# A change to a kernel

A Trainium2 kernel in raw Bass. Each change is traced through the code before it is run; then its result is given, and at the end why.

## The inputs

From the reference program:

~~~python
D_MODEL = 1024
BATCH = 1
SEQ = 256
DEPTH = 1
N_META = 16
EPS = 1e-6
BLOCK = 128
D_RNN = D_MODEL
RG_BLOCKS = 8
RG_BS = D_RNN // RG_BLOCKS
CONV_W = 4
RG_C = 8.0
MLA_HEADS = 16
Q_LORA = 384
KV_LORA = 256
QK_NOPE = 64
QK_ROPE = 32
V_DIM = 64
ROPE_BASE = 10000.0
PEER_HEADS = 8
PEER_NKEYS = 128
PEER_EXPERTS = PEER_NKEYS * PEER_NKEYS
PEER_QDIM = 256
PEER_TOPK = 16
IN_SIZES = (D_RNN, D_RNN, Q_LORA, KV_LORA, QK_ROPE, D_MODEL, D_MODEL)
IN_SPLITS = tuple(int(s) for s in np.cumsum(IN_SIZES)[:-1])
D_IN = int(sum(IN_SIZES))
DEPTH_2 = 2
N_A_LAYERS = DEPTH_2 // 2
N_B_LAYERS = DEPTH_2 - N_A_LAYERS
D_FF = ((8 * D_MODEL // 3) + 127) // 128 * 128
CONV_WIDTH = 31
HEAD_DIM = 128
N_HEADS = D_MODEL // HEAD_DIM
MOBA_BLOCK = 256
MOBA_TOPK = 3
Q_CHUNK = 32
RMS_EPS = 1e-6
LN_EPS = 1e-5
MACARON_WEIGHT = 0.5
NEG_INF = -1e30
_drawn_inputs = setup_inputs
def setup_inputs(seed=0):
    out = dict(first_inputs(seed))
    for name, value in second_inputs(seed + 1).items():
        if name != "x":
            out[name + "_2"] = value
    return out
def setup_inputs(seed=0):
    import zlib
    import numpy as np
    out = dict(_drawn_inputs(seed))
    spreads = {}
    factors = {'norm1_g': 3.36,
     'rg_ba': 8.0,
     'rg_bx': 6.246,
     'q_norm_g': 6.457,
     'kv_norm_g': 6.664,
     'final_g': 4.05,
     'ffn_norm_post_2': 3.606,
     'mix_norm_pre_2': 3.025,
     'mix_norm_post_2': 2.845,
     'conv_ln_b_2': 2.671,
     'kv_norm_2': 4.657,
     'norm2_g': 5.156,
     'conv_b_in_2': 4.89,
     'conv_b_dw_2': 3.556}
    for name, (base, spread) in spreads.items():
        noise = np.random.default_rng([zlib.crc32(name.encode()), seed]).standard_normal(out[name].shape)
        drawn = base * np.exp(spread * noise) if base else spread * noise
        out[name] = __import__('jax').numpy.asarray(drawn.astype(out[name].dtype))
    for name, factor in factors.items():
        out[name] = (out[name] * factor).astype(out[name].dtype)
    return out
~~~

## The kernel

This version passes the check below. Parts that the changes do not touch are left out, as marked.

~~~python
from contextlib import ExitStack
import numpy as np
import concourse.bass as bass
from concourse import mybir
F32 = mybir.dt.float32
F32R = mybir.dt.float32r
BF16 = mybir.dt.bfloat16
U32 = mybir.dt.uint32
ALU = mybir.AluOpType
ACT = mybir.ActivationFunctionType
AX = mybir.AxisListType.X
P = 128
D = 1024
DT = D // P
META = 16
SEQ = 256
T = META + SEQ
# ... lines 18 to 22 left out
PH, NK, TOPK = 8, 128, 16
FF = 2816
MT = FF // P
# ... lines 26 to 29 left out
RING = 3
AHEAD = 2
# ... lines 32 to 41 left out
STAGES = [("xr", 8), ("ckv", 2), ("kr", 1), ("cq", 3), ("gr", 8), ("grnn", 8), ("uq", 6), ("uk", 2),
# ... lines 43 to 45 left out
BASE = {}
_at = 0
for _name, _n in STAGES:
    BASE[_name] = _at
    _at += _n
NCHUNK = _at
COUNT = dict(STAGES)
LAG = 5
QO = []
# ... lines 55 to 57 left out
QO_AT = {_of: BASE["qo"] + _n for _n, _of in enumerate(QO)}
def build(nc, stream, vecs, rows_in, taps_in, rgw, h0_in, tokens_in, keys_in, rope_in, mask_in, dist_in, iota_in, ident_in,
          out):
    ctx = ExitStack()
    with ctx:
        def sb(name, shape, dt=F32):
            return ctx.enter_context(nc.sbuf_tensor(name, shape, dt))
        sems = {}
        def sem(name):
            if name not in sems:
                sems[name] = ctx.enter_context(nc.semaphore(name))
            return sems[name]
# ... lines 70 to 72 left out
        XH = sb("XH", [P, DT * T], F32R)
        XL = sb("XL", [P, DT * T], F32R)
# ... lines 75 to 88 left out
        out_ss, out_root, out_inv = tiny[:, 52:56], tiny[:, 56:58], tiny[:, 58:60]
        in_ss, in_root_, in_inv = tiny[:, 32:36], tiny[:, 36:38], tiny[:, 38:40]
        acc = [ctx.enter_context(nc.psum_tensor(f"acc{i}", [P, 512], F32)) for i in range(RING)]
        sums = ctx.enter_context(nc.psum_tensor("sums", [P, 512], F32))
        wide = ctx.enter_context(nc.psum_tensor("wide", [P, 4, 512], F32))
        def xt(x, n, nt=DT):
            return x[:, 0:nt * n].rearrange("p (t n) -> p t n", n=n)
        def ar(at, n, nt):
            return arena[:, at:at + nt * n].rearrange("p (t n) -> p t n", n=n)
        htok = res[:, :].rearrange("p (t n) -> p t n", n=D)
        rg = res[:, :].rearrange("p (g t n) -> p g t n", g=2, n=P)
        W = DT * T
# ... lines 101 to 125 left out
        XN = NK * SEQ - W
        assert o <= SQ
        sq = lambda n, nt=DT: ar(SQ, n, nt)
        xn = lambda n, nt=DT: ar(XN, n, nt)
# ... lines 130 to 164 left out
        parts_of = ar(XN, SEQ, 4)
        def doubled(n, g):
            at = 8448 + n * 2 * U if n < 4 else 11776
            return arena[:, at + g * U:at + (g + 1) * U]
        def conv_bank(q):
            return acc[(GO["cin"] + 16 + q) % RING]
# ... lines 171 to 177 stand in the diff
        rows_of = [zone[:, 0:D]] + [arena[:, at:at + D] for at in ROW_AT[1:]]
        bias = arena[:, 3072:3072 + D]
        bias_rest = arena[:, 26624:26624 + D]
        bias_parts = arena[:, 10752:11264].bitcast(BF16)
        pick = arena[:, 12352:12416].bitcast(BF16)
        iota = arena[:, pt_at:pt_at + NK]
# ... lines 184 to 190 left out
        def score_bank(h):
            return sums[:, :] if h == 0 else wide[:, h % 2, :]
# ... lines 193 to 214 left out
        def norm(name, src, nt, n, gain, goff, hi, lo):
            q = N()
            q.src, q.nt, q.n, q.gain, q.goff, q.hi, q.lo = src, nt, n, gain, goff, hi, lo
            q.tiles, q.index, q.splits = totals["tiles"], totals["norms"], totals["splits"]
# ... lines 219 to 224 left out
        def xsplit(name, nt, n, made=None, view=None):
            q = N()
            q.nt, q.n, q.splits = nt, n, totals["splits"]
            if made is None:
# ... lines 229 to 236 left out
        XHS, XLS = xt(XH, SEQ), xt(XL, SEQ)
# ... lines 238 to 247 left out
        ENDS = ["wout", "v", "ffn0", "cout", "ffn1", "ffn2", "qo", "ffn3"]
        WEIGHT = [1.0, 1.0, 0.5, 1.0, 0.5, 0.5, 1.0, 0.5]
        NEXT = ["n2", "pre0", "mixpre0", "pre1", "pre2", "kv2", "pre3", None]
        SPLIT = dict(n2=0, pre0=1, mixpre0=2, pre1=3, pre2=4, kv2=5, mixpre1=6, pre3=7)
        GAIN = dict(n2=("norm2", 0), pre0=("pre", 0), mixpre0=("mixpre", 0), pre1=("pre", 8), pre2=("pre", 16),
                    kv2=("kv2", 0), mixpre1=("mixpre", 8), pre3=("pre", 24))
        PIECES = [(0, 0), (0, 1), (1, 0), (1, 1)]
        NEW_ORDER = [(0, 0), (1, 0), (0, 1), (1, 1)]
        LN_ORDER = [("dw_joined", 2, 3), ("dw_joined", 4, 4), ("dw_joined", 6, 5), ("dw_joined", 8, 6),
                    ("dw_dve", 1, 0), ("dw_dve", 2, 1), ("dw_dve", 3, 2), ("dw_joined", 10, 7)]
        def piece(x, t, half):
            return x[:, t, half * 512:half * 512 + 512]
        def turned_into(k):
            return wide[:, (0, 2, 1, 3)[k // 2], (k % 2) * SEQ:(k % 2) * SEQ + SEQ]
        def gain_of(name):
            return lambda k: v_(GAIN[name][0], GAIN[name][1] + k)
        def rows_ready(B, r):
            if r < 3:
                return sem("rows"), 3 * B + r + 1
            return used, BASE[ENDS[B]] + COUNT[ENDS[B]]
        outputs_read = {"A": sem("read_by_act"), "V": sem("read_by_dve")}
        GO, EV, READ, OUTS, tally = {}, {}, {}, [], {"A": 0, "V": 0}
# ... lines 270 to 286 left out
        used, hi_done, lo_done = sem("chunk_used"), sem("w_hi"), sem("w_lo")
# ... lines 288 to 291 left out
        def _(sp):
            half = DT * T // 2
            for n in range(2):
                sp.dma_start(arena[:, n * half:(n + 1) * half], h0_in[:, n * half:(n + 1) * half]).then_inc(sem(f"tokens{n}"), 16)
# ... lines 296 to 298 left out
            for dst, src in [(ident[:, :], ident_in), (iota16[:, :], iota_in[:, 0:TOPK]), (iota, iota_in),
# ... lines 300 to 302 left out
                sp.dma_start(dst, src).then_inc(sem("consts"), 16)
# ... lines 304 to 314 left out
            for n, (t, half) in enumerate(NEW_ORDER):
                sp.wait_ge(sem("h_new"), 4 * 7 + n + 1)
                sp.dma_start(out[:, t * D + half * 512:t * D + half * 512 + 512],
                             piece(htok, t, half)).then_inc(sem("stored"), 16)
# ... lines 319 to 321 left out
        def _(act):
            def split(c, at=None):
                if at is None:
                    if c >= NCHUNK:
                        return
                    at, turns = c, c // RING + 1
                else:
                    turns = (at - c % RING) // RING + 1 if isinstance(at, int) else at
                act.wait_ge(landed[c % RING], 16 * turns)
                if c >= RING:
                    act.wait_ge(used, at - RING + 1)
                act.activation(whi[:, c % RING, :], raw[:, c % RING, :], ACT.Copy).then_inc(hi_done, 1)
            def split_loop(c, i, step):
                act.wait_ge(landed[c % RING], 16 * (c // RING + 1) + 16 * (step // RING) * i)
                act.wait_ge(used, c - RING + 1 + step * i)
                act.activation(whi[:, c % RING, :], raw[:, c % RING, :], ACT.Copy).then_inc(hi_done, 1)
            def do_norm(name, split_later=False, each=None):
                q = norms[name]
                for k in range(q.nt):
# ... lines 341 to 344 left out
                    act.activation(sq(q.n)[:, k, :], q.src[:, k, :], ACT.Square).then_inc(sem("squares"), 1)
# ... lines 346 to 348 left out
            def norm_root(name):
                q = norms[name]
                act.wait_ge(sem("sumsq"), q.index + 1)
                act.activation(rstd[:, 0:q.n], sums[:, 0:q.n], ACT.Sqrt, bias=epst[:, 0:1],
                               scale=1.0 / (P * q.nt)).then_inc(sem("rms"), 1)
            def preload(fn):
                at = 61 + [ACT.Sqrt, ACT.Silu, ACT.Sigmoid].index(fn)
                act.activation(tiny[:, at:at + 1], tiny[:, 60:61], fn)
            def bound(B):
                w2 = WEIGHT[B] ** -2
                for r, (t, half) in enumerate(PIECES):
                    if B < 2:
                        act.wait_ge(sem("summed"), 4 * B + r + 1)
                        src = piece(htok, t, half)
                    else:
                        act.wait_ge(*rows_ready(B, r))
                        src = wide[:, r, :]
                    act.activation(squares_of[:, r, :], src, ACT.Square,
                                   accum_out=out_ss[:, r:r + 1]).then_inc(sem("out_sq"), 1)
                    if half:
                        act.wait_ge(sem("out_sq"), 4 * B + r + 1)
# ... lines 370 to 376 left out
                gain = gain_of(name)
                for k in range(DT):
                    if k % 2 == 0:
                        act.wait_ge(sem("turned"), 4 * B + k // 2 + 1)
                    act.activation(XHS[:, k, :], turned_into(k), ACT.Copy, scale=gain(k)).then_inc(sem("in_hi"), 1)
                    if B > 0 and k % 4 == 3:
                        half = k // 4
# ... lines 384 to 387 left out
                if name == "kv2":
                    for p in range(4):
                        act.wait_ge(sem("in_lo"), DT * SPLIT["kv2"] + 2 * p + 2)
                        act.activation(HF[:, 2 * p:2 * p + 2, :].rearrange("p t n -> p (t n)"),
                                       wide[:, (0, 2, 1, 3)[p], :], ACT.Copy).then_inc(sem("kept"), 1)
            def in_root(B, then):
                act.wait_ge(sem("in_total"), B)
                act.activation(in_root_, in_ss[:, 0:2], ACT.Sqrt, bias=epst, scale=1.0 / D).then_inc(sem("in_rms"), 1)
                if then is not None:
                    preload(then)
# ... lines 398 to 411 left out
            def only_split(stage):
                for k in range(COUNT[stage]):
                    split(BASE[stage] + k + AHEAD)
# ... lines 415 to 489 left out
            def turned_probs(h):
# ... lines 491 to 494 left out
                act.activation(PT[0:META, h % 2, 512 + P:768], wide[0:META, 3, P:SEQ], ACT.Copy).then_inc(sem("a1pt"), 1)
            exps(0)
            act.wait_ge(used, BASE["uv"] + 2)
            act.activation(V1[:, 0, :], wide[:, 0:2, :], ACT.Copy).then_inc(sem("v1"), 1)
            for q in range(2):
                act.activation(V1[0:META, 2, q * 512:(q + 1) * 512], acc[uv_bank(q)][0:META, :], ACT.Copy).then_inc(sem("v1"), 1)
# ... lines 501 to 514 left out
            def attention2():
# ... lines 516 to 525 left out
                def turned_probs(h):
# ... lines 527 to 529 left out
                    act.activation(pt[:, h % 2, 0:512], acc[2][:, :], ACT.Copy).then_inc(sem("a2pt"), 1)
                def out_hi(h):
                    act.wait_ge(sem("a2pv"), h + 1)
                    if h >= 3:
                        act.wait_ge(used, QO_AT["o", h - 3] + 1)
# ... lines 535 to 571 left out
            def gelu(c, j, at, cnt):
                act.wait_ge(used, cnt)
# ... lines 574 to 600 left out
            def body(i, last=False):
                for u in range(6):
                    if last:
                        split(b + NK - 6 + u + AHEAD)
                    else:
                        split_loop(b + MIX + u + AHEAD, i, 6)
# ... lines 607 to 614 left out
            def coef_hi(j, at, cnt):
                if cnt is not None:
                    act.wait_ge(used, cnt)
# ... lines 618 to 624 left out
            preload(ACT.Sqrt)
            n = (NK - 3) // 6
            with act.Fori(0, n) as i:
                for u in range(1, 7):
                    split_loop(b + u + AHEAD, i, 6)
# ... lines 630 to 635 left out
            def ffn(f):
                b, mb = BASE[f"ffn{f}"], MT * f
                def silu(m, cnt):
                    act.wait_ge(sem("gate_scaled"), cnt)
                    act.activation(sgate[:, m % 2, :], sgate[:, m % 2, :], ACT.Silu).then_inc(sem("silu"), 1)
                def h_hi(m, cnt, at_used):
                    act.wait_ge(sem("h_full"), cnt)
# ... lines 643 to 656 stand in the diff
                    split_loop(c + 3, i, 6) if i is not None else split(c + 3)
                    if k == MT - 2:
                        preload(ACT.Sqrt)
                    h_hi(m, mb + m + 1 + jm, c + j)
                    split_loop(c + 4, i, 6) if i is not None else split(c + 4)
                step(0, None)
# ... lines 663 to 666 left out
                for k in range(2 * n + 1, MT - 1):
                    step(k, None)
                split(b + 3 * MT - 1 + 2)
# ... lines 670 to 672 left out
            in_root(2, ACT.Sigmoid)
            def double(k):
                n = DW_PE.index(k)
# ... lines 676 to 702 left out
            preload(ACT.Sqrt)
            act.wait_ge(sem("ln_var"), 1)
            act.activation(ln[:, 6:8], ln[:, 4:6], ACT.Sqrt, bias=tiny[:, 1:2]).then_inc(sem("ln_rms"), 1)
            preload(ACT.Silu)
            q = norms["conv"]
            for k in range(DT + 1):
                if k < DT:
                    act.wait_ge(sem("ln_x"), k + 1)
                    act.activation(xn(SEQ)[:, k, :], UC[:, k, :], ACT.Silu, bias=v_("ln_b", k),
# ... lines 712 to 715 left out
            preload(ACT.Sqrt)
            only_split("cout")
# ... lines 718 to 720 left out
            in_root(5, None)
# ... lines 722 to 724 left out
            def for_queries(k):
                act.wait_ge(sem("kept"), 4)
                act.wait_ge(used, BASE["v2"] + k + 1)
                act.activation(XHS[:, k, :], HF[:, k, :], ACT.Copy, scale=v_("mixpre", 8 + k)).then_inc(sem("in_hi"), 1)
# ... lines 729 to 734 left out
            for t in range(2):
                act.activation(V2[:, t, :], wide[:, 2 * t:2 * t + 2, :], ACT.Copy, scale=in_inv[:, t:t + 1]).then_inc(sem("v2"), 1)
# ... lines 737 to 740 left out
        def _(dve):
# ... lines 742 to 748 left out
            def split(c):
                if c >= NCHUNK:
                    return
                dve.wait_ge(hi_done, c + 1)
                V.tensor_tensor(wlo[:, c % RING, :], raw[:, c % RING, :], whi[:, c % RING, :].bitcast(F32),
                                ALU.subtract).then_inc(lo_done, 1)
            def split_loop(c, i, step):
                dve.wait_ge(hi_done, c + 1 + step * i)
                V.tensor_tensor(wlo[:, c % RING, :], raw[:, c % RING, :], whi[:, c % RING, :].bitcast(F32),
                                ALU.subtract).then_inc(lo_done, 1)
            def x_lo(name, one=None):
                q = norms[name]
                for k in range(q.nt) if one is None else (one,):
# ... lines 762 to 765 left out
                norm_x(name)
                x_lo(name)
            def norm_x(name):
                q = norms[name]
                dve.wait_ge(sem("rms"), q.index + 1)
                link(V.reciprocal(rstd[:, 0:q.n], rstd[:, 0:q.n]))
# ... lines 772 to 779 stand in the diff
                        .then_inc(sem("in_lo"), 1)
            def bound(B):
                w2 = WEIGHT[B] ** -2
                def add_rows(r):
                    t, half = PIECES[r]
                    dve.wait_ge(*rows_ready(B, r))
                    V.scalar_tensor_tensor(out=piece(htok, t, half), in0=wide[:, r, :], scalar=0.5 if B == 0 else 1.0,
                                           in1=piece(htok, t, half), op0=ALU.mult, op1=ALU.add).then_inc(sem("summed"), 1)
                def half_of(t):
                    dve.wait_ge(sem("out_sq"), 4 * B + 2 * t + 1)
                    V.tensor_scalar(out_ss[:, 2 * t:2 * t + 1], out_ss[:, 2 * t:2 * t + 1], w2 / D, w2 * EPS, ALU.mult,
                                    ALU.add).then_inc(sem("out_half"), 1)
# ... lines 792 to 834 stand in the diff
            def in_inverse(B):
                dve.wait_ge(sem("in_rms"), B)
                V.reciprocal(in_inv, in_root_).then_inc(sem("in_recip"), 1)
            def in_rstd(B):
                dve.wait_ge(sem("in_rb"), B)
                link(V.tensor_copy(rstd[:, 0:SEQ], sums[:, SEQ:2 * SEQ]))
            def only_split(stage):
                for k in range(COUNT[stage]):
                    split(BASE[stage] + k + AHEAD)
# ... lines 844 to 859 left out
            def conv4(k):
                dve.wait_ge(READ["xr"], EV["xr"] + k + 1)
                link(V.tensor_scalar(XC[:, k, :], XR[:, k, :], v_("conv_w", 24 + k), v_("conv_b", k), ALU.mult, ALU.add))
                for s in range(1, 4):
                    ins = V.scalar_tensor_tensor(out=XC[:, k, s:T], in0=XR[:, k, 0:T - s], scalar=v_("conv_w", 8 * (3 - s) + k),
                                                 in1=XC[:, k, s:T], op0=ALU.mult, op1=ALU.add)
# ... lines 866 to 881 left out
            V.tensor_tensor(KRT[64:96, :], KRT[64:96, :], KTMP[64:96, :], ALU.add).then_inc(sem("krt"), 1)
            only_split("cq")
# ... lines 884 to 922 left out
            def scan(k):
                V.tensor_tensor_scan(HR[:, k, :], XR[:, k, :], II[:, k, :], 0.0, ALU.mult, ALU.add).then_inc(sem("lru_done"), 1)
# ... lines 925 to 927 left out
            for n in range(16):
# ... lines 929 to 936 left out
                if n % 4 == 1:
                    dve.wait_ge(*OUTS[GO["uq"] + n])
                    for i in range(4):
                        V.tensor_tensor(Q1[64:96, n // 4 * 4 + i, :], qt[32 * i:32 * i + 32, 0, :], qt[32 * i:32 * i + 32, 1, :],
                                        ALU.add).then_inc(sem("q1"), 1)
# ... lines 942 to 950 left out
                    V.tensor_copy(K1[0:64, 2 * j + 1, :], m[64:128, 0:T]).then_inc(outputs_read["V"], 1)
            def scores(h):
                dve.wait_ge(sem("a1sc"), h + 1)
                for t in range(2):
# ... lines 955 to 958 left out
                    V.tensor_tensor(PR[:, s, 0:w], score_bank(h)[:, at:at + w], mask1[:, t, 0:w], ALU.add).then_inc(sem("a1sr"), 1)
# ... lines 960 to 977 left out
            V.tensor_copy(V1[:, 1, :].rearrange("p (a n) -> p a n", a=2), wide[:, 2:4, :]).then_inc(sem("v1_middle"), 1)
            b = BASE["gatt"]
            for p in range(18):
# ... lines 981 to 988 left out
                if p >= 9 and p <= 16:
# ... lines 990 to 992 left out
                    V.scalar_tensor_tensor(out=SG[:, k, :], in0=SG[:, k, :], scalar=1.0, in1=bank("wro", k)[:, 0:SEQ],
                                           op0=ALU.add, op1=ALU.mult).then_inc(READ["wro"], 1)
# ... lines 995 to 998 left out
            def attention2():
                pr = ar(12288, SEQ, 4)
                def masked(h):
# ... lines 1002 to 1004 left out
                    for t in range(2):
                        m = 2 * h + t
                        s, w = m % 4, KEYS["a2"][t]
                        V.scalar_tensor_tensor(out=pr[:, s, 0:w], in0=DIST[:, t, 0:w], scalar=float(2.0 ** (-(h + 1))),
                                               in1=acc[1][:, t * P:t * P + w], op0=ALU.mult, op1=ALU.add).then_inc(sem("a2sr"), 1)
# ... lines 1010 to 1024 left out
                for h in range(H2):
                    if h >= 1:
                        masked(h - 1)
                    split(QO_AT["q", h] + AHEAD)
                    dve.wait_ge(used, QO_AT["q", h] + 1)
                    V.scalar_tensor_tensor(out=Q2[:, h, :], in0=acc[0][:, 0:SEQ], scalar=SCALE2, in1=rstd[:, 0:SEQ],
# ... lines 1031 to 1033 left out
                    if h >= LAG:
                        split(QO_AT["o", h - LAG] + AHEAD)
                    if h >= 3:
                        out_lo(h - 3)
                masked(7)
                split(QO_AT["o", 3] + AHEAD)
                probs(7)
                out_lo(5)
                split(QO_AT["o", 4] + AHEAD)
                out_lo(6)
# ... lines 1044 to 1050 stand in the diff
            for k in range(DT):
                split(b + k + AHEAD)
                dve.wait_ge(used, b + k + 1)
                V.scalar_tensor_tensor(out=SA[:, k, :], in0=SA[:, k, :], scalar=1.0, in1=bank("wao", k)[:, 0:SEQ],
                                       op0=ALU.add, op1=ALU.mult).then_inc(READ["wao"], 1)
                dve.wait_ge(READ["wao"], EV["wao"] + k + 1)
                V.tensor_tensor(xn(SEQ)[:, k, :], SA[:, k, :], SG[:, k, :], ALU.add).then_inc(sem("x_full"), 1)
            x_lo("mixed")
            only_split("wout")
            bound(0)
            only_split("wq")
# ... lines 1062 to 1069 left out
            for t in range(2):
                for h in range(PH):
# ... lines 1072 to 1077 left out
                    link(V.tensor_tensor(cand.rearrange("p (a b) -> p a b", b=16),
                                         TV[:, m, :].unsqueeze(2).to_broadcast([P, 16, 16]),
                                         TV[:, m + 1, :].unsqueeze(1).to_broadcast([P, 16, 16]), ALU.add))
# ... lines 1081 to 1098 left out
            for t in range(2):
                for f, (sel, dst) in enumerate([(CAF, E1), (CBF, E2)]):
                    for h in (0, 4):
# ... lines 1102 to 1106 left out
                        link(V.tensor_reduce(dst[:, at:at + 64].rearrange("p (h k) -> p h k", h=4), eqb, AX, ALU.add))
# ... lines 1108 to 1154 left out
            def gate_group(m, g, chunks):
# ... lines 1156 to 1158 left out
                V.tensor_tensor(dst, dst, wide[:, m % 2, :].rearrange("p (a j) -> p j a", a=4),
# ... lines 1160 to 1167 left out
            def body(i, last=False):
                for u in range(6):
                    for m in GROUPS[u]:
                        if not (last and m == 7):
                            one_hots(m + 1, 8 * i + m + 1)
                        if m == GROUPS[u][0]:
# ... lines 1174 to 1176 left out
                            else:
                                split_loop(BASE["u"] + MIX + u + AHEAD, i, 6)
# ... lines 1179 to 1184 left out
            def coef_lo(j, at, cnt):
                dve.wait_ge(sem("coef_hi"), cnt)
# ... lines 1187 to 1195 left out
            with dve.Fori(0, n) as i:
                for u in range(1, 7):
                    split_loop(b + u + AHEAD, i, 6)
# ... lines 1199 to 1201 left out
                if j + 2 < NK:
                    coef_lo(j + 2, j + 2, j + 3)
            bound(1)
            def ffn(f):
                b, mb = BASE[f"ffn{f}"], MT * f
                def gate_scaled(m, g3, at_used):
# ... lines 1208 to 1235 stand in the diff
                    sp_(c + 4)
                step(0, None)
                n = 10 if f < 3 else 9
                with dve.Fori(0, n) as i:
                    step(1, i)
# ... lines 1241 to 1247 stand in the diff
            b = BASE["cin"]
            chained = {}
            def tap(k, s):
                if s == 0:
                    dve.wait_ge(READ["cin"], EV["cin"] + k + 1)
                    ins = V.tensor_scalar(UC[:, k, :], UP[:, k, 0:SEQ], v_("w_dw", k), v_("b_dw", k), ALU.mult, ALU.add)
                else:
                    dve.wait_ge(chain, chained[k])
                    ins = V.scalar_tensor_tensor(out=UC[:, k, :], in0=UP[:, k, s:s + SEQ], scalar=v_("w_dw", 8 * s + k),
                                                 in1=UC[:, k, :], op0=ALU.mult, op1=ALU.add)
# ... lines 1258 to 1263 left out
            def join(q):
# ... lines 1265 to 1267 left out
                V.scalar_tensor_tensor(out=UC[64 * g:64 * g + 64, DW_PE[n], :], in0=conv_bank(q)[0:64, 0:SEQ],
                                       scalar=vec[0:64, VEC["b_dw2"] + q:VEC["b_dw2"] + q + 1], in1=parts_of[0:64, q % 4, :],
                                       op0=ALU.add, op1=ALU.add).then_inc(sem("dw_joined"), 1)
            for k in range(16):
# ... lines 1272 to 1274 left out
                if k % 2:
# ... lines 1276 to 1283 left out
                    V.scalar_tensor_tensor(out=UP[:, j, TAPS - 1:], in0=hfull[:, j % 2, :],
                                           scalar=v_("b_in", j), in1=sgate[:, j % 2, :], op0=ALU.add,
# ... lines 1286 to 1304 left out
            dve.wait_ge(sem("ln_spread"), 1)
            for k in range(DT):
                link(V.tensor_tensor(UC[:, k, :], UC[:, k, :], sums[:, SEQ:2 * SEQ], ALU.mult))
                V.tensor_tensor(UC[:, k, :], UC[:, k, :], acc[2][:, 0:SEQ], ALU.subtract).then_inc(sem("ln_x"), 1)
                if k >= 3:
# ... lines 1310 to 1316 stand in the diff
            for k in range(8):
                split(BASE["k2"] + k + AHEAD)
                if k == 0:
                    in_inverse(5)
                if k == 1:
# ... lines 1322 to 1326 left out
            def for_queries(k):
                dve.wait_ge(sem("in_hi"), DT * SPLIT["mixpre1"] + k + 1)
                V.scalar_tensor_tensor(out=XLS[:, k, :], in0=HF[:, k, :], scalar=v_("mixpre", 8 + k),
                                       in1=XHS[:, k, :].bitcast(F32), op0=ALU.mult, op1=ALU.subtract).then_inc(sem("in_lo"), 1)
# ... lines 1331 to 1339 left out
        def _(pe):
# ... lines 1341 to 1356 left out
            def chunk_out(dst, c, xh, xl, name=None, halfway=None):
                for k in range(DT):
                    if name is not None:
                        pe.wait_ge(sem("x_lo"), norms[name].splits + k + 1)
                    ins = passes(dst, c % RING, k, xh[:, k, :], xl[:, k, :], k == 0, k == DT - 1)
                    if halfway is not None and k == DT // 2 - 1:
                        halfway()
                return ins
            def first_pair(c, dst0, dst1, hi, hi0, lo, lo0, xh=XHS, xl=XLS, B=None):
                def high(ks):
                    for k in ks:
# ... lines 1368 to 1391 left out
            def in_spread(B):
                pe.wait_ge(sem("in_recip"), B)
                for h in range(2):
                    ins = mm(sums[:, SEQ + h * P:SEQ + (h + 1) * P], in_inv[:, h:h + 1].to_broadcast([P, P]),
                             ident[:, :], start=True, stop=True)
                ins.then_inc(sem("in_rb"), 1)
# ... lines 1398 to 1403 left out
            def turn_half(B, half):
                src = hn if B == 0 else htok
                for p in (2 * half, 2 * half + 1):
                    pe.wait_ge(sem("h_new"), 4 * B + 2 * (p // 2) + 2)
# ... lines 1408 to 1412 left out
            def lin(stage, name, n=SEQ, after_pair=None):
                b, first = BASE[stage], 0
                if name in SPLIT or name in PAIRED and stage in ("xr", "wao"):
# ... lines 1416 to 1419 left out
                    else:
                        made = sem("in_hi"), DT * SPLIT[name], sem("in_lo"), DT * SPLIT[name]
# ... lines 1422 to 1428 left out
                for k in range(first, COUNT[stage]):
                    pe.wait_ge(lo_done, b + k + 1)
                    free(stage, k)
                    chunk_out(bank(stage, k)[:, 0:n], b + k, q.hi[:, :, q.n - n:q.n], q.lo[:, :, q.n - n:q.n],
                              name if k == 0 else None,
                              (lambda: in_spread(after_pair)) if k == 2 and after_pair in (2, 5) else None).then_inc(used, 1)
# ... lines 1435 to 1457 left out
                                ins.then_inc(sem("rows"), 1)
# ... lines 1459 to 1547 left out
            for p in range(18):
                if p < 16:
# ... lines 1550 to 1554 left out
                    chunk_out(bank("gatt", p)[:, 0:SEQ], b + p, hi, lo, "yin" if p == 8 else None).then_inc(used, 1)
# ... lines 1556 to 1561 left out
            def attention2():
# ... lines 1563 to 1565 left out
                def q_chunk(h):
                    c = QO_AT["q", h]
                    pe.wait_ge(lo_done, c + 1)
                    if h == 0:
                        pe.wait_ge(READ["k2"], EV["k2"] + 8)
                        for k in range(DT):
                            pe.wait_ge(sem("in_lo"), DT * SPLIT["mixpre1"] + k + 1)
                            ins = passes(acc[0][:, 0:SEQ], c % RING, k, XHS[:, k, :], XLS[:, k, :], k == 0, k == DT - 1)
                        ins.then_inc(used, 1)
                    else:
                        pe.wait_ge(sem("q2_read"), h)
                        chunk_out(acc[0][:, 0:SEQ], c, XHS, XLS).then_inc(used, 1)
# ... lines 1578 to 1648 left out
            def u_chunk(j, at_lo, at_read, halfway=None):
                pe.wait_ge(lo_done, at_lo)
                pe.wait_ge(READ["u"], at_read)
                chunk_out(bank("u", j)[:, 0:SEQ], b + j, XHS, XLS, halfway=halfway).then_inc(used, 1)
# ... lines 1653 to 1658 left out
            for n, src in enumerate((E1, E2, TKG)):
                for t in range(2):
                    at = (n % 2) * 256 + t * P
                    ins = nc.tensor.transpose(wide[:, n // 2, at:at + P], src[:, t * P:(t + 1) * P], ident[:, :])
# ... lines 1663 to 1667 left out
            def gate_products(m, g):
# ... lines 1669 to 1672 left out
                for a in range(4):
                    second, first = of_group(onehots, s, 0)[:, a, 1, :], of_group(onehots, s, 1)[:, a, :, :]
                    for n, part in enumerate((first[:, 0, :], first[:, 1, :], last_part(s)[:, a, :])):
                        ins = mm(wide[:, s, a * P:(a + 1) * P], part, second, start=n == 0, stop=n == 2)
                ins.then_inc(sem("g_mm"), 1)
            with pe.Fori(0, BODIES) as i:
                for u in range(6):
                    m = GROUPS[u][0]
                    halfway = u in (1, 2, 4, 5)
                    u_chunk(MIX + u, b + MIX + u + 1 + 6 * i, e + MIX + u - 2 + 6 * i,
                            (lambda: gate_products(m, 8 * i + m)) if halfway else None)
                    for m in GROUPS[u][1 if halfway else 0:]:
                        gate_products(m, 8 * i + m)
            def rows_out(c, xh, xl, first, last=False):
                for t, half in PIECES:
                    dst, x = wide[:, 2 * t + half, :], slice(t * P, t * P + P)
                    w = slice(half * 512, half * 512 + 512)
# ... lines 1690 to 1692 left out
                    if last and (t, half) != (1, 1):
                        ins.then_inc(sem("rows"), 1)
# ... lines 1695 to 1702 left out
            n = (NK - 3) // 6
            with pe.Fori(0, n) as i:
                for u in range(1, 7):
                    v_chunk(u, b + u + 1 + 6 * i, u + 1 + 6 * i)
            for j in range(6 * n + 1, NK):
                v_chunk(j, b + j + 1, j + 1, last=j == NK - 1)
# ... lines 1709 to 1719 stand in the diff
                    chunk_out(acc[c % RING][:, 0:SEQ], c, XHS, XLS).then_inc(used, 1)
                def down(c, k, at, cnt, first=False, last=False):
                    pe.wait_ge(lo_done, at + 1)
                    pe.wait_ge(sem("h_lo"), cnt)
                    rows_out(c, hh[:, k % 2, :], hl[:, k % 2, :], first, last).then_inc(used, 1)
                first_pair(b, acc[b % RING][:, 0:SEQ], acc[(b + 1) % RING][:, 0:SEQ], sem("in_hi"),
                           DT * SPLIT[f"pre{f}"], sem("in_lo"), DT * SPLIT[f"pre{f}"],
# ... lines 1727 to 1734 stand in the diff
                with pe.Fori(0, 10) as i:
                    step(1, i)
                    step(2, i)
                down(b + 3 * MT - 1, MT - 1, b + 3 * MT - 1, mb + MT, last=True)
                bound((2, 4, 5, 7)[f])
            ffn(0)
# ... lines 1741 to 1769 left out
            for t, half in PIECES:
                mm(wide[:, 2 * t + half, :], pick[0:96, :], bias_parts[0:96, half * 512:half * 512 + 512], start=True, stop=False,
                   skip_group_check=True)
            pe.wait_ge(sem("ln_scales"), 1)
            for at, dst in ((8, sums[:, SEQ:2 * SEQ]), (10, acc[2][:, 0:SEQ])):
# ... lines 1775 to 1778 left out
            tokens_out("cout", "conv", BANKS, None, biased=True)
# ... lines 1780 to 1789 left out
        def _(pool):
# ... lines 1791 to 1807 left out
            pool.dma_start(rows_of[0], rows_in[0]).then_inc(sem("row0"), 16)
            pool.wait_ge(used, BASE["v"] + NK)
            pool.dma_start(rows_of[1], rows_in[1]).then_inc(sem("row1"), 16)
# ... lines 1811 to 1835 left out
            for n in range(2, 5):
                pool.wait_ge(used, BASE["ffn0"] + 40 + 4 * n)
                pool.dma_start(rows_of[n], rows_in[n]).then_inc(sem(f"row{n}"), 16)
            pool.dma_start(arena[:, 11264:11776], dist_in).then_inc(sem("dist"), 16)
            for n, B in ((5, 2), (6, 3)):
                pool.wait_ge(sem("h_new"), 4 * B + 4)
                pool.dma_start(rows_of[n], rows_in[n]).then_inc(sem(f"row{n}"), 16)
# ... lines 1843 to 1851 left out
def _layout(x, meta_tokens, norm1_g, w_in, conv_w, conv_b, rg_wa, rg_ba, rg_wx, rg_bx, rg_lambda,
# ... lines 1853 to 1899 left out
    rows = np.stack([np.broadcast_to(g, (P, D)) for g in gains])
# ... lines 1901 to 1911 left out
    half = ROPE // 2
    inv = np.power(f(10000.0), -np.arange(half, dtype=f) * f(2.0 / ROPE)).astype(f)
# ... lines 1914 to 1939 left out
~~~

## The check

Each version is built for the chip and then run in the instruction-level simulator with its race detector on. The run must end, and the outputs must be finite and agree with the reference within bounds. A version can fail by a data race, a semaphore race, a deadlock, NaN or inf, wrong values, a read of memory that it has not written, or a refusal by the build. The simulator fills memory that was never written with NaN and refuses most reads of bytes that still belong to an earlier tile.

## Change 1, to the kernel above

~~~diff
--- before.py
+++ after.py
@@ -171,7 +171,7 @@
         ln = tiny[:, 16:32]
         KTMP = arena[:, XN:XN + T]
         HF = ar(16384, SEQ, DT)
-        z = ar(XN, 512, 2)
+        z = ar(XN, 512, 4)
         hn = arena[:, XN:XN + 2 * D].rearrange("p (t n) -> p t n", n=D)
         squares_of = ar(SQ, 512, 4)
         ROW_AT = [None, 0, 1024, 14336, 15360, 0, 1024]
@@ -643,14 +643,17 @@
                     if at_used is not None:
                         act.wait_ge(used, at_used)
                     act.activation(hh[:, m % 2, :], hfull[:, m % 2, :], ACT.Copy).then_inc(sem("h_hi"), 1)
-                in_root((1, 3, 4, 6)[f], ACT.Silu)
+                in_root((1, 3, 4, 6)[f], None)
                 split(b + 3)
+                preload(ACT.Silu)
                 silu(0, mb + 1)
+                split(b + 4)
                 h_hi(0, mb + 1, None)
                 def step(k, i):
                     c = b + 2 + 3 * k
                     m = k + 1
-                    split_loop(c + 2, i, 6) if i is not None else split(c + 2)
+                    if k > 0:
+                        split_loop(c + 2, i, 6) if i is not None else split(c + 2)
                     j = 0 if i is None else 6 * i
                     jm = 0 if i is None else 2 * i
                     silu(m, mb + m + 1 + jm)
@@ -772,8 +775,8 @@
                 for k in range(q.nt):
                     V.scalar_tensor_tensor(out=xn(q.n)[:, k, :], in0=q.src[:, k, :], scalar=v_(q.gain, q.goff + k),
                                            in1=rstd[:, 0:q.n], op0=ALU.mult, op1=ALU.mult).then_inc(sem("x_full"), 1)
-            def lo_of_turned(I, gain, src):
-                for k in range(DT):
+            def lo_of_turned(I, gain, src, ks):
+                for k in ks:
                     dve.wait_ge(sem("in_hi"), DT * I + k // 2 * 2 + 2)
                     V.scalar_tensor_tensor(out=XLS[:, k, :], in0=src(k), scalar=gain(k),
                                            in1=XHS[:, k, :].bitcast(F32), op0=ALU.mult, op1=ALU.subtract)\
@@ -792,43 +795,59 @@
                 def invert(t):
                     dve.wait_ge(sem("out_rms"), 2 * B + t + 1)
                     link(V.reciprocal(out_inv[:, t:t + 1], out_root[:, t:t + 1]))
-                def scaled(t, half, n):
-                    inv, row = out_inv[:, t:t + 1], rows_of[B - 1][:, half * 512:half * 512 + 512]
+                def with_row(r):
+                    t, half = PIECES[r]
+                    dve.wait_ge(sem("out_sq"), 4 * B + r + 1)
+                    V.tensor_tensor(z[:, r, :], wide[:, r, :], rows_of[B - 1][:, half * 512:half * 512 + 512],
+                                    ALU.mult).then_inc(sem("with_row"), 1)
+                def new_rows(t, half):
+                    inv, r = out_inv[:, t:t + 1], 2 * t + half
                     if B == 0:
-                        V.tensor_scalar(piece(hn, t, half), piece(htok, t, half), inv, None, ALU.mult).then_inc(sem("h_new"), 1)
+                        ins = V.tensor_scalar(piece(hn, t, half), piece(htok, t, half), inv, None, ALU.mult)
                     elif B == 1:
-                        V.scalar_tensor_tensor(out=piece(htok, t, half), in0=piece(htok, t, half), scalar=inv, in1=row,
-                                               op0=ALU.mult, op1=ALU.mult).then_inc(sem("h_new"), 1)
+                        ins = V.scalar_tensor_tensor(out=piece(htok, t, half), in0=piece(htok, t, half), scalar=inv,
+                                                     in1=rows_of[0][:, half * 512:half * 512 + 512], op0=ALU.mult, op1=ALU.mult)
                     else:
-                        V.scalar_tensor_tensor(out=z[:, n % 2, :], in0=wide[:, 2 * t + half, :], scalar=inv, in1=row,
-                                               op0=ALU.mult, op1=ALU.mult).then_inc(sem("scaled"), 1)
-                def added(t, half, n):
-                    if B >= 2:
-                        dve.wait_ge(sem("scaled"), 4 * (B - 2) + n + 1)
-                        V.tensor_tensor(piece(htok, t, half), piece(htok, t, half), z[:, n % 2, :], ALU.add).then_inc(sem("h_new"), 1)
+                        dve.wait_ge(sem("with_row"), 4 * (B - 2) + NEW_ORDER.index((t, half)) + 1)
+                        ins = V.scalar_tensor_tensor(out=piece(htok, t, half), in0=z[:, r, :], scalar=inv,
+                                                     in1=piece(htok, t, half), op0=ALU.mult, op1=ALU.add)
+                    ins.then_inc(sem("h_new"), 1)
                 if B == 0:
                     dve.wait_ge(sem("tokens_in"), 16)
                 if B == 1:
                     dve.wait_ge(sem("unparked"), 16)
+                if B > 0:
+                    dve.wait_ge(sem(f"row{B - 1}"), 16)
                 if B < 2:
                     for r in range(4):
                         add_rows(r)
                         if r == 2:
                             half_of(0)
+                    invert(0)
+                    new_rows(0, 0)
+                    half_of(1)
+                    invert(1)
+                    for t, half in NEW_ORDER[1:]:
+                        new_rows(t, half)
                 else:
                     half_of(0)
-                if B > 0:
-                    dve.wait_ge(sem(f"row{B - 1}"), 16)
-                invert(0)
-                scaled(0, 0, 0)
-                half_of(1)
-                added(0, 0, 0)
-                invert(1)
-                for n in range(1, 4):
-                    scaled(*NEW_ORDER[n], n)
-                    added(*NEW_ORDER[n], n)
+                    with_row(0)
+                    invert(0)
+                    new_rows(0, 0)
+                    half_of(1)
+                    with_row(2)
+                    invert(1)
+                    new_rows(1, 0)
+                    split(BASE[ENDS[B]] + COUNT[ENDS[B]] + 1)
+                    with_row(1)
+                    new_rows(0, 1)
+                    with_row(3)
+                    new_rows(1, 1)
                 if NEXT[B] is not None:
-                    lo_of_turned(SPLIT[NEXT[B]], gain_of(NEXT[B]), turned_into)
+                    lo_of_turned(SPLIT[NEXT[B]], gain_of(NEXT[B]), turned_into, range(4))
+                    if B in (1, 3, 4, 6):
+                        split(BASE[ENDS[B]] + COUNT[ENDS[B]] + AHEAD)
+                    lo_of_turned(SPLIT[NEXT[B]], gain_of(NEXT[B]), turned_into, range(4, DT))
                     if B > 0:
                         dve.wait_ge(sem("in_sq"), 4 * B)
                         V.tensor_tensor(in_ss[:, 0:2], in_ss[:, 0:2], in_ss[:, 2:4], ALU.add).then_inc(sem("in_total"), 1)
@@ -1044,7 +1063,6 @@
                 split(QO_AT["o", 5] + AHEAD)
                 out_lo(7)
                 split(QO_AT["o", 6] + AHEAD)
-                split(QO_AT["o", 7] + AHEAD)
             x_lo("o1")
             b = BASE["wao"]
             dve.wait_ge(READ["gatt"], EV["gatt"] + DT)
@@ -1208,28 +1226,30 @@
                     dve.wait_ge(used, at_used)
                     V.tensor_tensor(sgate[:, m % 2, :], acc[g3][:, 0:SEQ], rstd[:, 0:SEQ],
                                     ALU.mult).then_inc(sem("gate_scaled"), 1)
-                def h_full(m, u3, at_used, cnt):
+                def h_full(m, u3, at_used, cnt, then_split=None):
                     dve.wait_ge(sem("silu"), cnt)
                     V.tensor_tensor(sgate[:, m % 2, :], sgate[:, m % 2, :], rstd[:, 0:SEQ], ALU.mult).then_inc(sem("silu_scaled"), 1)
                     dve.wait_ge(used, at_used)
                     dve.wait_ge(sem("silu_scaled"), cnt)
                     V.tensor_tensor(hfull[:, m % 2, :], sgate[:, m % 2, :], acc[u3][:, 0:SEQ], ALU.mult).then_inc(sem("h_full"), 1)
+                    if then_split is not None:
+                        split(then_split)
                     dve.wait_ge(sem("h_hi"), cnt)
                     V.tensor_tensor(hl[:, m % 2, :], hfull[:, m % 2, :], hh[:, m % 2, :].bitcast(F32),
                                     ALU.subtract).then_inc(sem("h_lo"), 1)
-                split(b + 2)
                 in_inverse((1, 3, 4, 6)[f])
-                split(b + 3)
                 in_rstd((1, 3, 4, 6)[f])
                 gate_scaled(0, b % RING, b + 1)
-                h_full(0, (b + 1) % RING, b + 2, mb + 1)
+                split(b + 3)
+                h_full(0, (b + 1) % RING, b + 2, mb + 1, b + 4)
                 def step(k, i):
                     c = b + 2 + 3 * k
                     m = k + 1
                     sp_ = (lambda x: split_loop(x, i, 6)) if i is not None else split
                     j = 0 if i is None else 6 * i
                     jm = 0 if i is None else 2 * i
-                    sp_(c + 2)
+                    if k > 0:
+                        sp_(c + 2)
                     gate_scaled(m, c % RING, c + 1 + j)
                     sp_(c + 3)
                     h_full(m, (c + 1) % RING, c + 2 + j, mb + m + 1 + jm)
@@ -1241,7 +1261,6 @@
                     step(2, i)
                 for k in range(2 * n + 1, MT - 1):
                     step(k, None)
-                split(b + 3 * MT - 1 + 2)
                 bound((2, 4, 5, 7)[f])
             ffn(0)
             link(V.memset(UP[:, :, 0:TAPS - 1], 0.0))
@@ -1310,7 +1329,8 @@
                     x_lo("conv", k - 3)
             for k in range(DT - 3, DT):
                 x_lo("conv", k)
-            only_split("cout")
+            for k in range(7):
+                split(BASE["cout"] + k + AHEAD)
             bound(3)
             ffn(1)
             ffn(2)
@@ -1709,11 +1729,11 @@
             bound(1)
             def ffn(f):
                 b, mb = BASE[f"ffn{f}"], MT * f
-                def gate(c, at, cnt, halfway=None):
+                def gate(c, at, cnt):
                     pe.wait_ge(lo_done, at + 1)
                     if cnt is not None:
                         pe.wait_ge(sem("gate_scaled"), cnt)
-                    chunk_out(acc[c % RING][:, 0:SEQ], c, XHS, XLS, halfway=halfway).then_inc(used, 1)
+                    chunk_out(acc[c % RING][:, 0:SEQ], c, XHS, XLS).then_inc(used, 1)
                 def up(c, at, was, cnt):
                     pe.wait_ge(lo_done, at + 1)
                     pe.wait_ge(was, cnt)
@@ -1727,8 +1747,9 @@
                            B=(1, 3, 4, 6)[f])
                 def step(k, i):
                     c, j, jm = b + 2 + 3 * k, 0 if i is None else 6 * i, 0 if i is None else 2 * i
-                    gate(c, c + j, mb + k + 1 + jm if k else None,
-                         (lambda: in_spread((1, 3, 4, 6)[f])) if k == 0 else None)
+                    if k == 0:
+                        in_spread((1, 3, 4, 6)[f])
+                    gate(c, c + j, mb + k + 1 + jm if k else None)
                     up(c + 1, c + 1 + j, sem("h_full") if k else sem("gate_scaled"), mb + k + 1 + jm)
                     down(c + 2, k, c + 2 + j, mb + k + 1 + jm, first=k == 0)
                 step(0, None)
~~~

### Trace

1. Hunks in order.
 - `z` goes from 2 to 4 slots of 512 at `XN`.
 - ACT `ffn` start: `in_root(..., None)`, Silu preload after `split(b + 3)`, `split(b + 4)` moved between `silu(0)` and `h_hi(0)`, and step 0 skips `split(c + 2)`.
 - `lo_of_turned` gains `ks`.
 - DVE `bound`: `with_row` (semaphore `with_row`, reads `wide`, writes `z`) and `new_rows` (increments `h_new`) replace `scaled`/`added`. The row wait moves up, and two splits enter.
 - The last DVE split before `bound` goes from qo, cout and ffn.
 - DVE `ffn` start: `split(b + 2)` leaves, `split(b + 3)` moves behind `gate_scaled(0)`, and `b + 4` goes inside `h_full`.
 - PE: `in_spread` runs before the gate of step 0, not halfway through it.

2. Space of `z`. `XN` = 128·256 − 8·272 = 30592, so four slots end at 32640. `hn` already covers that same span (2·1024) and `xn(256)` covers 8·256 = 2048. Rows sit at 0, 1024, 14336 and 15360, `bias_rest` ends at 27648 and `HF` ends at 18432, so none is touched. Does `z[:, 2:4]` hit live `xn` at B=3? DVE finishes `x_lo("conv", 7)` before `bound(3)`, and the squares it then waits for follow PE's cout products. Buffers defined in lines 130 to 164 are left out, so nothing is claimed about them.

3. `with_row` counts. The calls are r = 0, 2, 1, 3, i.e. (0,0), (1,0), (0,1), (1,1), which is `NEW_ORDER`. The waits are `4 * (B - 2) + index + 1`: 1,2,3,4 for B=2, 5 to 8 for B=3, 21 to 24 for B=7. Bounds run 2 (ffn0), 3, 4, 5, 6, 7, each giving four increments. The read of `z` after its write on DVE therefore has its semaphore.

4. PSUM banks. Can DVE read `wide[:, r]` while ACT squares it? `with_row` waits `out_sq` at 4B+r+1, an increment on ACT's own read of bank r, and ACT has then moved to later banks. PE's transposes go to banks 0, 2, 1, 3 and wait `h_new` at 4B+2 for the first two. `h_new` = 4B+2 comes from `new_rows(1, 0)`, whose `with_row` wait (index 1, count 2) covers the reads of banks 0 and 2. Banks 1 and 3 are read before 4B+3 and 4B+4, while PE waits 4B+4. No overlap in any order.

5. Deadlock inside the norm? ACT squares r=0,1, takes the root for t=0 (the interior lines are left out), then squares r=2,3. DVE: `half_of(0)` (4B+1), `with_row(0)`, `invert(0)` (`out_rms` 2B+1), `new_rows(0,0)`, `half_of(1)` (4B+3), `with_row(2)` (4B+3), `invert(1)`. `with_row(0)` needs only a square already made, and `half_of(1)` still precedes `invert(1)`. No square that a `with_row` waits for needs anything that stands behind that `with_row`.

6. Values and legality. The result was wide·inv·row + h; it is now (wide·row)·inv + h, which differs only by rounding. `with_row` has one PSUM input, `new_rows` none. B=0 and B=1 keep their expressions, and order (0,0), `half_of(1)`, `invert(1)`, then the other three.

7. Row buffers. At B=1 the wait on `row0` now precedes `add_rows`. The issue of row0 stands before pool's wait for `BASE["v"] + NK`; any earlier pool wait is in lines left out. For B≥2 it only moves before `half_of(0)`: row1 waits `used`, rows 2 to 4 `used` in ffn0, rows 5 and 6 `h_new` 12 and 16. Row5 overwrites arena 0, row1's place. `h_new` = 12 comes after all four `with_row` of B=2, so it is not early. Row6 at 1024 follows B=3, reader of row2, likewise.

8. Split end+1. Let e = `BASE[ENDS[B]] + COUNT`. The ffn tail splits, at k = MT−2 with c = e−4, chunks e−2, e−1 and e; e+1 was then `b + 3 * MT + 1`. It now sits after `new_rows(1, 0)`. PE's last `down` needs only chunk e−1. Cout now stops at `BASE + 6 + 2` = e, and qo at `o6 + 2`, also e. Each skipped chunk is done in `bound`, so none is doubled. For B=7 e+1 exceeds `NCHUNK` and returns. B<2 takes no such split. Is the high half there? ACT issues `split(b + 3 * MT - 1 + 2)` and `only_split("cout")`; its wait is `used` ≥ e−1, met by PE's stage. For qo the ACT line is unseen, but the old DVE waited for it before `half_of(0)`, so ACT cannot have put it behind `out_half`.

9. Split e+2 for B in (1,3,4,6). It waits `hi_done` ≥ e+3 between the low halves of k=3 and k=4. Could ACT's `split(b + 2)` depend on something DVE does later? The printed ACT `ffn` opens with `in_root`, then `split(b + 3)`, so chunk b+2 comes before `in_root` and does not need `in_total`. Its own wait is `used` ≥ b, reached when the ending stage finishes. The exact ACT line is left out; its printed k loop waits only on `turned`, and PE's transposes wait on `h_new`, already 4B+4. The following stages cin and k2 (B=2, 5) still start their splits at e+2, matching their exclusion. The `wlo` slot was chunk e−1's, free through ACT's `used` wait.

10. `ffn` start, ffn0. ACT: root, hi b+3 (`used` ≥ b+1), `silu(0)` on `gate_scaled` mb+1, hi b+4 (`used` ≥ b+2), `h_hi(0)`. PE: pair gives `used` b+2, `in_spread` on `in_recip`, gate b+2 on `lo_done` b+3 (made in `bound`), up b+3, down b+4. DVE: `in_inverse`, `in_rstd`, `gate_scaled(0)`, lo b+3, `silu_scaled`, `h_full`, lo b+4, then `h_hi`. Does lo b+4 before the `h_hi` wait form a cycle? ACT's hi b+4 precedes its `h_hi(0)` and needs only the finished pair. Each link is met.

11. Steps. k=0 omits c+2 = b+4 on both ACT and DVE, then both take b+5 and b+6. In the loop k=1 starts at c+2 = b+7, k=2 at b+10, and the next trip adds 6. The sequence has no gap. The last step gives e, as in step 8.

12. `in_spread` before the gate writes `sums[:, 256:512]`. The DVE copy waits `in_rb`, and the bank differs from `acc`. It has `start=True, stop=True`, and moving it out of the gate's group leaves accumulation flags alone. `in_recip` needs `in_rms`, which needs `in_total`; DVE issues that after the low halves, none of which needs the spread.

13. `lo_of_turned` has one printed caller, converted to two ranges 0..3 and 4..7. The in-hi waits DT·I + 2, 4, 6, 8 and in-lo counts stay in order.

14. Weighing: no printed line yields a fault. The riskiest new access is `with_row` reading `wide[:, r, :]` beside ACT squares and PE transposes; it is closed by the wait on `out_sq` at `4 * B + r + 1` and by `h_new` following `with_row`. What remains uncertain is unseen tenants of the upper half of `z` and the unseen ACT split. The forecast is that the version passes.

Verdict before the run: it passes the check (chance of passing: 86 in 100).

### Result

The version passed the check.

## Why change 1 passed

A near version failed with a data race:

~~~text
PsumBankConflict: PSUM bank conflict (core 0): DVE READ(wide) and the earlier Activation READ(wide) both use PSUM bank 6, partitions 0-31, and nothing orders them: the earlier instruction is Activation instruction #1238 and engine DVE is only synchronized with Activation instructions through #1237.
Prior Instruction I-1803 : ACT Activation wait:S[rows]>=9 out=[dt.float32@arena_set+29440:[[32768, 128], [1, 512]], dt.float32@tiny_set+54:[[64, 128], [1, 1]]] in=[dt.float32@wide_set+1024:[[2048, 128], [1, 512]], 0, 1, 0] func=ActivationFunctionType.Square  update:S[out_sq]++1
[cut]
~~~

From that version to this one:

~~~diff
--- before.py
+++ after.py
@@ -798,5 +798,5 @@
                 def with_row(r):
                     t, half = PIECES[r]
-                    dve.wait_ge(*rows_ready(B, r))
+                    dve.wait_ge(sem("out_sq"), 4 * B + r + 1)
                     V.tensor_tensor(z[:, r, :], wide[:, r, :], rows_of[B - 1][:, half * 512:half * 512 + 512],
                                     ALU.mult).then_inc(sem("with_row"), 1)
@@ -809,5 +809,5 @@
                                                      in1=rows_of[0][:, half * 512:half * 512 + 512], op0=ALU.mult, op1=ALU.mult)
                     else:
-                        dve.wait_ge(sem("with_row"), 4 * (B - 2) + r + 1)
+                        dve.wait_ge(sem("with_row"), 4 * (B - 2) + NEW_ORDER.index((t, half)) + 1)
                         ins = V.scalar_tensor_tensor(out=piece(htok, t, half), in0=z[:, r, :], scalar=inv,
                                                      in1=piece(htok, t, half), op0=ALU.mult, op1=ALU.add)
@@ -835,9 +835,10 @@
                     invert(0)
                     new_rows(0, 0)
+                    half_of(1)
                     with_row(2)
-                    half_of(1)
-                    with_row(1)
                     invert(1)
                     new_rows(1, 0)
+                    split(BASE[ENDS[B]] + COUNT[ENDS[B]] + 1)
+                    with_row(1)
                     new_rows(0, 1)
                     with_row(3)
@@ -1063,5 +1064,4 @@
                 out_lo(7)
                 split(QO_AT["o", 6] + AHEAD)
-                split(QO_AT["o", 7] + AHEAD)
             x_lo("o1")
             b = BASE["wao"]
@@ -1262,5 +1262,4 @@
                 for k in range(2 * n + 1, MT - 1):
                     step(k, None)
-                split(b + 3 * MT - 1 + 2)
                 bound((2, 4, 5, 7)[f])
             ffn(0)
@@ -1331,5 +1330,6 @@
             for k in range(DT - 3, DT):
                 x_lo("conv", k)
-            only_split("cout")
+            for k in range(7):
+                split(BASE["cout"] + k + AHEAD)
             bound(3)
             ffn(1)
~~~

The easiest place to break is `with_row(2)`: DVE reads `wide[:, r, :]` while ACT's Square reads the same bank. The code keeps it right with `dve.wait_ge(sem("out_sq"), 4 * B + r + 1)`, an increment carried by that very Square.

The near version waited `rows_ready(B, r)`, which only says that PE has filled the bank. ACT starts on the same event. The message's `S[rows]>=9` is 3·2+2+1, so B=2, r=2; `wide_set+1024` is slot 2, bank 6 after three `acc` banks and `sums`. The DVE read is likely `with_row(2)`, since the message does not print its instruction. There it stood before `half_of(1)`. The other three were covered indirectly: r=0 by `half_of(0)`, r=1 by `invert(0)`, r=3 by `invert(1)`. Now `half_of(1)` comes first and the direct wait names the same count, 4B+3.

In the kernel before the change, each `scaled` read followed `invert(t)`, hence `out_rms`, hence both squares of that t.

The rule comes from the message and from the Trainium skill's PSUM page: two different engines on one bank and quadrant at once collide, reads against reads included. PE's transposes stay clear because `h_new` at 4B+2 and 4B+4 follows the DVE reads.

The trace in hindsight. The forecast was right. Step 4 decided it: it asked whether DVE could read `wide[:, r]` while ACT squares it and closed that with `out_sq` at 4B+r+1. Step 3's recount of the `with_row` counts holds too. Steps 2, 5, 7, 8 and 9 leaned partly on left-out lines: the tenants of the upper half of `z`, the root's interior, pool waits before row0, and the ACT splits of qo and of chunk b+2. The pass settles those doubts for the simulator only; a chip was not run.

To carry over. When a PSUM read is moved earlier on one engine, check that it waits on the other engine's read of that bank, not only on the write that filled it, and test each piece separately, since neighbouring waits may cover only some.
